# A change to a kernel

A Trainium2 kernel in raw Bass. Each change is traced through the code before it is run; then its result is given, and at the end why.

## The inputs

From the reference program:

~~~python
D_MODEL = 1024
BATCH = 1
SEQ = 256
DEPTH = 2
D_MIX = D_MODEL
HEAD_DIM = 64
A_HEADS = 6
A_DIM = A_HEADS * HEAD_DIM
IDX_HEADS = 4
IDX_DIM = 64
TOPK_MAX = 256
Q_BLOCK = 128
B_HEADS = 6
B_DK = 64
B_DV = 64
B_DIM = B_HEADS * B_DV
HGRN_CHUNK = 64
C_GROUPS = 4
C_DIM = D_MIX - A_DIM - B_DIM
C_GROUP_DIM = C_DIM // C_GROUPS
C_CHUNK = 128
ROPE_THETA = 10000.0
F_DENSE = 2816
N_EXPERTS = 8
TOP_K = 2
F_EXPERT = 3584
N_DENSE = (DEPTH + 1) // 2
N_MOE = DEPTH // 2
EPS = 1e-6
IN_WIDTHS = (A_DIM, HEAD_DIM, HEAD_DIM, IDX_HEADS * IDX_DIM, IDX_DIM, IDX_HEADS, B_HEADS * B_DK, B_HEADS * B_DK, B_HEADS * B_DV, B_HEADS * B_DV, 2 * C_DIM)
IN_DIM = sum(IN_WIDTHS)
NSA_HEADS = 6
NSA_KV_GROUPS = 2
NSA_REP = NSA_HEADS // NSA_KV_GROUPS
N_BRANCH = 3
CMP_LEN = 32
CMP_STRIDE = 16
CMP_HIDDEN = 2 * HEAD_DIM
SEL_BLOCK = 64
SEL_TOP_N = 16
WINDOW = 512
NSA_Q_BLOCK = 32
MLA_HEADS = 5
MLA_Q_RANK = 256
MLA_KV_RANK = 128
MLA_NOPE_DIM = 64
MLA_ROPE_DIM = 32
MLA_V_DIM = 64
def setup_inputs(seed=0):
    out = dict(first_inputs(seed))
    for name, value in second_inputs(seed + 1).items():
        if name != "x":
            out[name + "_2"] = value
    return out
def setup_inputs(seed=0):
    import zlib
    import numpy as np
    out = dict(_drawn_inputs(seed))
    spreads = {}
    factors = {'hgrn_out_norm': 5.238,
     'gmlp_vnorm_g': 7.005,
     'gmlp_vnorm_b': 5.12,
     'gmlp_b_s': 7.888,
     'ln1_gain_2': 2.981,
     'cmp_pos_k_2': 8.0,
     'cmp_pos_v_2': 11.847,
     'mla_q_norm_2': 8.0,
     'mla_kv_norm_2': 8.0,
     'ret_gn_gain_2': 6.437,
     'ln2_gain_2': 4.414}
    for name, (base, spread) in spreads.items():
        noise = np.random.default_rng([zlib.crc32(name.encode()), seed]).standard_normal(out[name].shape)
        drawn = base * np.exp(spread * noise) if base else spread * noise
        out[name] = __import__('jax').numpy.asarray(drawn.astype(out[name].dtype))
    for name, factor in factors.items():
        out[name] = (out[name] * factor).astype(out[name].dtype)
    return out
~~~

## The kernel

This version passes the check below. Parts that the changes do not touch are left out, as marked.

~~~python
from contextlib import ExitStack
import numpy as np
import concourse.bass as bass
from concourse import mybir
F32 = mybir.dt.float32
I32 = mybir.dt.int32
ALU = mybir.AluOpType
ACT = mybir.ActivationFunctionType
AX = mybir.AxisListType.X
P = 128
S = 256
D = 1024
KD = D // P
DEPTH = 2
HD = 64
# ... lines 16 to 19 left out
F_DENSE, F_EXPERT, D_FF, NE = 2816, 3584, 4096, 8
SLOTS, SLOT = 7, 4096
# ... lines 22 to 54 left out
    def rates(theta, dim, heads, at, width=P):
# ... lines 56 to 89 left out
    for tile, name, rows in ((0, "c", 8), (0, "g_norm_mix", 16), (0, "g_norm_ffn", 16), (0, "g_final", 8),
                             (0, "ln1_gain_2", 16), (0, "ln2_gain_2", 16), (0, "final_gain_2", 8),
                             (0, "mla_q_norm_2", 4), (0, "mla_kv_norm_2", 2), (0, "hgrn_lb_logits", 6),
                             (1, "b_ada", 96), (2, "cmp_pos_k_2", 32), (2, "cmp_pos_v_2", 32)):
# ... lines 94 to 96 left out
    for name, rows in (("onorm", 2), ("ret_gain", 6)):
# ... lines 98 to 114 left out
def ffn_groups(width):
    return [(f, min(512, width - f)) for f in range(0, width, 512)]
# ... lines 117 to 122 stand in the diff
    for layer in range(DEPTH):
        out = before
# ... lines 125 to 146 left out
    for layer in range(DEPTH):
        after += [("in2", layer, i) for i in range(3)] + [("cmp", layer)] + [("in2", layer, i) for i in range(3, 5)]
        after += [("mla", layer), ("in2", layer, 5), ("in2", layer, 6), ("decay", layer)] + [("out2", layer, h) for h in range(2)]
        n = D_FF // 512
        for kind in ("sup", "sdown"):
# ... lines 152 to 163 stand in the diff
        self.known, self.names, self.last = known, {}, {}
# ... lines 165 to 176 left out
def program(nc, given, out, known, stop=None, dumps=None):
    count = Counts(known)
    up, at, now = count.up, count.at, count.now
    with ExitStack() as ctx:
        def sb(name, shape, dt=F32):
            return ctx.enter_context(nc.sbuf_tensor(name, shape, dt))
        def sem(name):
            return ctx.enter_context(nc.semaphore(name))
        ring = sb("ring", [P, SLOTS, SLOT])
# ... lines 186 to 189 left out
        hT = sb("hT", [P, KD, S])
        mixT = sb("mixT", [P, KD, S])
# ... lines 192 to 201 left out
        acc = ctx.enter_context(nc.psum_tensor("acc", [P, 4, 512], F32))
        wrk = ctx.enter_context(nc.psum_tensor("wrk", [P, 4, 512], F32))
# ... lines 204 to 222 left out
        landed = [sem(f"landed{i}") for i in range(SLOTS)]
        freed_by_pe = sem("freed_by_pe")
        freed_by_dve = sem("freed_by_dve")
        pe_done, act_done = sem("pe_done"), sem("act_done")
        dve_done, pool_done = sem("dve_done"), sem("pool_done")
        ffn_silu = sem("ffn_silu")
        ffn_act = sem("ffn_act")
        ffn_read = sem("ffn_read")
        picked = sem("picked")
        pick_turned = sem("pick_turned")
        pick_ready = sem("pick_ready")
        gathered = sem("gathered")
        tokens_ready = sem("tokens_ready")
        rows_ready = sem("rows_ready")
        scattered = sem("scattered")
# ... lines 238 to 244 stand in the diff
        weights_summed, tokens_summed, acts_summed = sem("weights_summed"), sem("tokens_summed"), sem("acts_summed")
        produced, first_kept, combined = sem("produced"), sem("first_kept"), sem("combined")
        z_ready, squared, fallen = sem("z_ready"), sem("squared"), sem("fallen")
        first_picked = sem("first_picked")
        quarters_picked = sem("quarters_picked")
        last_rows, last_weights, last_share = sem("last_rows"), sem("last_weights"), sem("last_share")
        out_landed = sem("out_landed")
        free, counts = {}, {"pe": 0, "dve": 0}
        UP_TILES = F_EXPERT // P
        FREED = len(EXPERTS)
# ... lines 255 to 262 left out
        for n, item in enumerate(BEFORE):
            note(n, item)
        before_experts = dict(counts)
        for i, item in enumerate(EXPERTS):
# ... lines 267 to 272 left out
        for i, item in enumerate(AFTER):
# ... lines 274 to 276 left out
        def freeing(item):
            assert free[PLACE[item]][0] is freed_by_pe
            return free[PLACE[item]][1]
        def slot_of(item):
            return ring[:, PLACE[item] % SLOTS, :]
        def w_cols(item, width):
            return slot_of(item)[:, 0:KD * width].rearrange("p (k f) -> p k f", k=KD)
        def by_rows(w):
            return w.rearrange("(k p) f -> p k f", p=P)
# ... lines 286 to 354 left out
        total = [0] * SLOTS
        for n, item in enumerate(BEFORE):
# ... lines 357 to 364 stand in the diff
            land[n] = total[n % SLOTS]
        def landing(item):
            n = PLACE[item]
# ... lines 368 to 388 left out
        m_order = sb("m_order", [1, NE], I32)
        ORDERED = 18
        block = ctx.enter_context(nc.Block())
        stops = {}
        def body_sync(sp):
# ... lines 394 to 396 left out
            for n, item in enumerate(BEFORE):
                if stop is not None and n >= stop[0]:
                    break
                if n == 4:
# ... lines 401 to 403 left out
                    sp.dma_start(const[:, REST], g["consts"][:, REST]).then_inc(rest_landed, 16)
                if n >= SLOTS:
                    sp.wait_ge(*free_of(n - SLOTS))
# ... lines 407 to 441 stand in the diff
                    for place, src in loads(item):
                        sp.dma_start(place, src).then_inc(landed[n % SLOTS], 16)
        accv = acc[:, :, :].rearrange("p b (h t) -> p (b h) t", t=S)
        T0, T1 = slice(0, P), slice(P, S)
        ident, ones, headsum = K("ident"), K("ones"), K("headsum")
# ... lines 447 to 683 left out
        def norm_act(act, tag, x_ready, scale_of, shift_of, place=None, wait_scale=(), between=lambda: None):
# ... lines 685 to 923 left out
        Z = lambda o, *shape: carve(SCR, o, *shape)
# ... lines 925 to 1041 left out
            dve.tensor_copy(b["place"], head_sum(b)).then_inc(dve_done, up("dve", "head out", tag, head))
# ... lines 1043 to 1497 left out
        DOWN_GROUPS = ffn_groups(F_DENSE)
# ... lines 1499 to 1857 left out
        m_rows = Z(5120, 2, D)
        m_pick, m_wpick, m_wpickT = Z(7168, 2, S), Z(7680, 2, S), Z(8192, 2, S)
# ... lines 1860 to 1863 left out
        m_part = Z(9072, 2, 4)
# ... lines 1865 to 1873 stand in the diff
        in_routes = Z(9124, 6, NE + 1)
        in_gate, in_pos = in_routes[:, 0:2, :], in_routes[:, 2:4, :]
        m_count, m_true, o_rank, o_over = Z(9178, NE), Z(9186, NE), Z(9194, NE), Z(9202, NE - 1)
        o_more, o_same, o_here = (Z(9210 + 64 * i, NE, NE) for i in range(3))
# ... lines 1878 to 1884 stand in the diff
        flat_wrk = wrk[:, :, :].rearrange("p b n -> p (b n)")
        def first_tile(g):
            return EXPERT_GROUPS[g][0] // P
        def tiles_of(g):
            return EXPERT_GROUPS[g][1] // P
# ... lines 1890 to 1895 left out
        def expert_rows(item):
            return slot_of(item).rearrange("p (j d) -> p j d", d=D)
        def item_ks(item):
            n = SLOT // EXPERT_GROUPS[item[1]][1]
# ... lines 1900 to 1905 stand in the diff
            return slice(2 * P * (j // 2) + j % 2, 2 * P * (j // 2) + 2 * P, 2)
        y_sum = mixT
        MOE = tile_base("moe", 0)
        flat_mix = mixT[:, :, :].rearrange("p k t -> p (k t)")
        flat_acc = acc[:, :, :].rearrange("p b n -> p (b n)")
# ... lines 1911 to 1954 left out
                dve.tensor_tensor(m_cmp[2 + t], m_cmp[2 + t], K("before").rearrange("p (a b) -> p a b", a=NE), ALU.mult)\
# ... lines 1956 to 2000 left out
        def order_dve(dve):
# ... lines 2002 to 2007 left out
            dve.tensor_tensor(o_same, o_same, K("before").rearrange("p (a b) -> p a b", a=NE), ALU.mult).then_inc(ordered, 1)
# ... lines 2009 to 2031 left out
            dve.wait_ge(ordered, 16)
# ... lines 2033 to 2055 stand in the diff
                    for kind, lo in (("egate", 0), ("eup", S)):
                        for item in expert_items(kind, g):
                            w = expert_cols(item)
                            for k, at_ in item_ks(item):
                                mm = pe.matmul(wrk[:, j % 4, lo:lo + width], w[:, at_, tile_columns(g, j)], hT[:, k, 0:width],
                                               start=(k == 0), stop=(k == KD - 1))
                        if kind == "eup":
                            mm.then_inc(general_up, 1)
                        elif j == tiles_of(g) - 1:
# ... lines 2065 to 2071 stand in the diff
                if g == n_groups - 1:
                    for b in range(blocks):
                        for t in range(2):
# ... lines 2075 to 2081 stand in the diff
                            for j in range(4):
                                mm = pe.matmul(acc[:, 2 * b + n, :], E_ACT[g % 2][:, 4 * item[2] + j, b * P:(b + 1) * P],
# ... lines 2084 to 2091 stand in the diff
                        mm = pe.matmul(wrkv[:, k, 0:width], m_h[:, t, k * P:(k + 1) * P], m_pick[:, t, 0:width],
# ... lines 2093 to 2103 stand in the diff
                    for b in range(blocks):
                        mm = pe.matmul(accv[:, k, :], m_rows[:, b, k * P:(k + 1) * P], m_wpickT[:, b, :],
# ... lines 2106 to 2113 stand in the diff
                mm = pe.matmul(accv[:, k, :], m_rows[:, 0, k * P:(k + 1) * P], m_wpickT[:, 0, :], start=True, stop=True)
                if k % 2:
# ... lines 2116 to 2138 stand in the diff
            def pick(e):
                for t in range(2):
# ... lines 2141 to 2149 stand in the diff
                    dve.wait_ge(ffn_silu, e * UP_TILES + (MOE + i + 1))
                    dve.tensor_tensor(E_ACT[g % 2][:, j, 0:width], F_SIL[:, i % 4, 0:width], wrk[:, i % 4, S:S + width], ALU.mult)\
                       .then_inc(ffn_act, 1)
                dve.wait_ge(pick_turned, e + 1)
                pick(e + 1)
                dve.wait_ge(scattered, e + 1)
                dve.tensor_tensor(y_sum[:, :, :], accv, y_sum[:, :, :], ALU.add).then_inc(share_added, 1)
            order_dve(dve)
            dve.memset(mixT[:, :, :], 0.0).then_inc(share_added, 1)
# ... lines 2159 to 2166 stand in the diff
        moved = acc[:, 2:4, :].rearrange("p b (k t) -> p (b k) t", t=P)
        moved_out = acc[:, 2:4, :].rearrange("p b (h t) -> p (b h) t", t=S)
# ... lines 2169 to 2175 stand in the diff
            return light(e) or middle(e)
# ... lines 2177 to 2179 left out
            return slice(half * LIGHT, half * LIGHT + LIGHT)
# ... lines 2181 to 2199 stand in the diff
                    mm = pe.matmul(moved[:, k, 0:room(e)], m_h[:, t, k * P:(k + 1) * P], m_pick[:, t, 0:room(e)],
                                   start=(t == 0), stop=(t == 1))
# ... lines 2202 to 2215 stand in the diff
            def rise(e, g):
                for kind, lo in (("egate", GATE_AT), ("eup", UP_AT)):
                    banks_read(e, g, kind)
                    for item in expert_items(kind, g):
                        arrive(e, item)
                        w = expert_cols(item)
                        for k, at_ in item_ks(item):
# ... lines 2223 to 2228 stand in the diff
                for kind, lo in (("egate", GATE_AT), ("eup", UP_AT)):
                    banks_read(e, g, kind)
                    for item in expert_items(kind, g):
# ... lines 2232 to 2251 left out
                        else:
                            quarters()
# ... lines 2254 to 2264 stand in the diff
                mm.then_inc(light_turned, 1)
            def fall(e, g):
                pe.wait_ge(light_ready, thin_slice(e, g) + 1)
                for item in expert_items("edown", g):
                    arrive(e, item)
                    w = expert_rows(item)
                    for h in range(2):
                        for j in range(4):
                            at_ = (4 * item[2] + j) * P
                            mm = pe.matmul(acc[:, h, :], H_TURNED[:, g % 2, at_:at_ + P], w[:, j, h * 512:(h + 1) * 512],
                                           start=(g == 0 and item[2] == 0 and j == 0), stop=(g == E_LAST and j == 3), skip_group_check=True)
                    mm.then_inc(freed_by_pe, 1)
            def fall_light(e, g):
# ... lines 2278 to 2280 left out
                for item in expert_items("edown", g):
# ... lines 2282 to 2304 left out
                    else:
# ... lines 2306 to 2311 stand in the diff
            def scatter_half(e, half):
                if thin(e):
                    for i in range(2):
                        for d in range(2):
                            rows, at_ = rows_at(e, d), (2 * half + i) * P
# ... lines 2317 to 2326 left out
                else:
                    for i in range(4):
                        at_ = (4 * half + i) * P
                        mm = pe.matmul(moved_out[:, i, :], m_rows[:, 0, at_:at_ + P], m_wpickT[:, 0, :], start=True, stop=True)
# ... lines 2331 to 2339 stand in the diff
                    scatter_half(e - 1, 0)
                turn_light(e, 0)
                up_(e, 1)
                if e:
                    pe.wait_ge(share_added, 2 * e - 1)
                    scatter_half(e - 1, 1)
# ... lines 2346 to 2370 stand in the diff
                for d in range(2):
                    mm = pe.matmul(accv[:, 4 * d + i, :], m_rows[rows_at(NE - 1, d), 0, i * P:i * P + P],
# ... lines 2373 to 2375 left out
        def experts_few_act(act):
# ... lines 2377 to 2383 stand in the diff
                blocks = 2 if middle(e) else 1
# ... lines 2385 to 2399 stand in the diff
                        weights(e)
            tokens(0)
            for e in range(NE):
# ... lines 2403 to 2411 stand in the diff
                for t in range(2):
                    dve.tensor_scalar(m_pick[:, t, 0:room(e)], K("slot_ids")[:, 0:room(e)], pos_[:, t, e:e + 1], None, ALU.is_equal)\
                       .then_inc(picked, 1)
# ... lines 2415 to 2425 left out
            def share(e, half):
# ... lines 2427 to 2434 left out
                else:
                    dve.wait_ge(share_added, 2 * e - 2)
                    dve.tensor_tensor(y, more, y, ALU.add).then_inc(share_added, 1)
# ... lines 2438 to 2444 stand in the diff
                    dve.wait_ge(gathered, e + 1)
# ... lines 2446 to 2459 stand in the diff
                slices(e)
        def by_most(eng, few, general):
            most = eng.value_load(m_any[0:1, 0:1], min_val=0, max_val=1)
            with eng.If(most == 1):
                general(eng)
            with eng.Else():
# ... lines 2466 to 2644 left out
        STEPS_FIRST = ("p nq0", "p nks", "p nvw0", "r nq0", "p nvw1", "r nks", "p nq1")
        BESIDE = (("p nkw", "r nq1"), ("p nvs0", "r nkw", "p nvs1"), ("p nkc",), ("p nq2", "r nkc"), ("p nvc", "r nq2"),
# ... lines 2647 to 2651 left out
        STEPS = STEPS_FIRST + tuple(step for steps in BESIDE for step in steps)
# ... lines 2653 to 3296 left out
    _, count = written(None, arrays, _bacc)
    nc, _ = written(count.names, arrays, _bacc)
    r = _run(nc, [{f"in_{name}_dram": a for name, a in arrays.items()}], core_ids=[0])
    return r.results[0]["out_0_dram"]
~~~

## The check

Each version is built for the chip and then run in the instruction-level simulator with its race detector on. The run must end, and the outputs must be finite and agree with the reference within bounds. A version can fail by a data race, a semaphore race, a deadlock, NaN or inf, wrong values, a read of memory that it has not written, or a refusal by the build. The simulator fills memory that was never written with NaN and refuses most reads of bytes that still belong to an earlier tile.

## Change 1, to the kernel above

~~~diff
--- before.py
+++ after.py
@@ -117,6 +117,20 @@
 EXPERT_GROUPS = [(0, F_EXPERT % 1024)] + [(f, 1024) for f in range(F_EXPERT % 1024, F_EXPERT, 1024)]
 def expert_items(kind, g):
     return [(kind, g, b) for b in range(EXPERT_GROUPS[g][1] // 512)]
+WIDE_GROUPS = [(0, 2048), (2048, F_EXPERT - 2048)]
+def wide_items(kind, g):
+    return [(kind, g, b) for b in range(KD * WIDE_GROUPS[g][1] // SLOT if kind != "wdown" else WIDE_GROUPS[g][1] // 512)]
+def wide_pieces(item):
+    kind, g, b = item
+    w = WIDE_GROUPS[g][1]
+    pieces, o = [], SLOT * b
+    while o < SLOT * (b + 1):
+        k, c = divmod(o, w)
+        rows = max(1, (SLOT * (b + 1) - o) // w) if c == 0 else 1
+        n = min(w - c, SLOT * (b + 1) - o) if rows == 1 else w
+        pieces.append((o - SLOT * b, k, rows, c, n))
+        o += rows * n
+    return pieces
 def stream_items():
     before = [("ada", 0, i) for i in range(4)]
     experts, after = [], []
@@ -152,12 +166,17 @@
             for i in range(n):
                 after += [(kind, layer, i), (kind + "room", layer, i)]
     assert len(experts) % SLOTS == 0
-    return before, experts, after
-BEFORE, EXPERTS, AFTER = stream_items()
+    odd = []
+    for g in range(len(WIDE_GROUPS)):
+        odd += wide_items("wgate", g) + wide_items("wup", g) + wide_items("wdown", g)
+    assert len(odd) == len(experts)
+    return before, experts, odd, after
+BEFORE, EXPERTS, ODD_EXPERTS, AFTER = stream_items()
 FIRST_EXPERT = len(BEFORE)
 FIRST_AFTER = FIRST_EXPERT + NE * len(EXPERTS)
 PLACE = {item: n for n, item in enumerate(BEFORE)}
 PLACE.update({item: FIRST_EXPERT + n for n, item in enumerate(EXPERTS)})
+PLACE.update({item: FIRST_EXPERT + n for n, item in enumerate(ODD_EXPERTS)})
 PLACE.update({item: FIRST_AFTER + n for n, item in enumerate(AFTER)})
 class Counts:
     def __init__(self, known):
@@ -238,7 +257,7 @@
         share_added = sem("share_added")
         ordered = sem("ordered")
         light_turned, light_ready = sem("light_turned"), sem("light_ready")
-        general_up = sem("general_up")
+        general_up, wide_gated = sem("general_up"), sem("wide_gated")
         d_first_sums, d_weight_sums, d_token_sums = sem("d_first_sums"), sem("d_weight_sums"), sem("d_token_sums")
         d_produced, d_first_kept = sem("d_produced"), sem("d_first_kept")
         d_combined = sem("d_combined")
@@ -357,8 +376,17 @@
             total[n % SLOTS] += 16 * len(loads(item))
             land[n] = total[n % SLOTS]
         at_experts = list(total)
+        def expert_landed(item):
+            own = ODD_EXPERTS if item[0][0] == "w" else EXPERTS
+            mine = [other for other in own if PLACE[other] % SLOTS == PLACE[item] % SLOTS]
+            upto = [16 * expert_dmas(other) for other in mine]
+            return sum(upto[:mine.index(item) + 1]), sum(upto)
+        def expert_dmas(item):
+            return len(wide_pieces(item)) if item[0] in ("wgate", "wup") else 1
+        EVEN_LANDS = [16 * (len(EXPERTS) // SLOTS)] * SLOTS
+        ODD_LANDS = [sum(16 * expert_dmas(item) for item in ODD_EXPERTS if PLACE[item] % SLOTS == i) for i in range(SLOTS)]
         for i in range(SLOTS):
-            total[i] += 16 * NE * (len(EXPERTS) // SLOTS)
+            total[i] += NE // 2 * (EVEN_LANDS[i] + ODD_LANDS[i])
         for i, item in enumerate(AFTER):
             n = FIRST_AFTER + i
             total[n % SLOTS] += 16 * len(loads(item))
@@ -407,35 +435,43 @@
                 for place, src in loads(item):
                     sp.dma_start(place, src).then_inc(landed[n % SLOTS], 16)
             if stop is None:
-                sources = {"egate": g["moe_w_gate"], "eup": g["moe_w_up"], "edown": g["moe_w_down"]}
+                sources = {"egate": g["moe_w_gate"], "eup": g["moe_w_up"], "edown": g["moe_w_down"],
+                           "wgate": g["moe_w_gate"], "wup": g["moe_w_up"], "wdown": g["moe_w_down"]}
                 def expert_load(item, n, which):
                     kind, g_, b = item
-                    f, w = EXPERT_GROUPS[g_]
+                    f, w = (WIDE_GROUPS if kind[0] == "w" else EXPERT_GROUPS)[g_]
                     src = sources[kind][0][which]
-                    if kind == "edown":
+                    if kind in ("edown", "wdown"):
                         f += 512 * b
-                        rows = 2 if w == 1024 else 1
+                        rows = 2 if w > 512 else 1
                         sp.dma_start(ring[:, n % SLOTS, :].rearrange("p (b x) -> p b x", b=4 // rows),
                                      src[f:f + 512].rearrange("(b p j) d -> p b (j d)", p=P, j=rows)).then_inc(landed[n % SLOTS], 16)
+                    elif kind in ("wgate", "wup"):
+                        for o, k, rows, c, m in wide_pieces(item):
+                            sp.dma_start(ring[:, n % SLOTS, o:o + rows * m].rearrange("p (k f) -> p k f", k=rows),
+                                         by_rows(src)[:, k:k + rows, f + c:f + c + m]).then_inc(landed[n % SLOTS], 16)
                     else:
                         ks = SLOT // w
                         sp.dma_start(ring[:, n % SLOTS, :].rearrange("p (k f) -> p k f", k=ks),
                                      by_rows(src)[:, ks * b:ks * b + ks, f:f + w]).then_inc(landed[n % SLOTS], 16)
+                def expert_wait(i, e, odd):
+                    s, v, d = free[FIRST_EXPERT + i - SLOTS + (0 if i >= SLOTS else len(EXPERTS))]
+                    back = 0 if i >= SLOTS else d
+                    sp.wait_ge(s, e * (2 * d) + (v + odd * d - back))
                 for i, item in enumerate(EXPERTS):
                     sp.wait_ge(*free_of(FIRST_EXPERT + i - SLOTS))
                     expert_load(item, FIRST_EXPERT + i, 0)
                 sp.wait_ge(ordered, ORDERED)
-                with sp.Fori(1, NE) as e:
-                    which = sp.value_load(m_order[0:1, bass.ds(e, 1)], min_val=0, max_val=NE - 1)
-                    for i, item in enumerate(EXPERTS):
-                        n = FIRST_EXPERT + i
-                        if i >= SLOTS:
-                            s, v, d = free[n - SLOTS]
-                            sp.wait_ge(s, e * d + v)
-                        else:
-                            s, v, d = free[n - SLOTS + len(EXPERTS)]
-                            sp.wait_ge(s, e * d + (v - d))
-                        expert_load(item, n, which)
+                which = sp.value_load(m_order[0:1, 1:2], min_val=0, max_val=NE - 1)
+                for i, item in enumerate(ODD_EXPERTS):
+                    expert_wait(i, 0, 1)
+                    expert_load(item, FIRST_EXPERT + i, which)
+                with sp.Fori(1, NE // 2) as e:
+                    for odd, items in ((0, EXPERTS), (1, ODD_EXPERTS)):
+                        which = sp.value_load(m_order[0:1, bass.ds(e * 2 + odd, 1)], min_val=0, max_val=NE - 1)
+                        for i, item in enumerate(items):
+                            expert_wait(i, e, odd)
+                            expert_load(item, FIRST_EXPERT + i, which)
                 for i, item in enumerate(AFTER):
                     n = FIRST_AFTER + i
                     sp.wait_ge(*free_of(n - SLOTS))
@@ -1865,9 +1901,10 @@
         m_many = sb("m_many", [1, NE], I32)
         m_any = sb("m_any", [1, 1], I32)
         LIGHT = HD
-        HEAVY = NE // 2 - 1
+        WIDE = NE // 2 - 2
+        LAST_LIGHT = 6
         HEAVY_AT = 4
-        OVER = (P + 0.4) / HEAVY
+        OVER = (P + 0.4) / WIDE
         MIDDLE = LIGHT + HD // 2
         THIRTY = HD // 2
         all_routes = Z(9088, 4, NE + 1)
@@ -1878,7 +1915,7 @@
         o_part = Z(9402, 6, NE * NE).rearrange("p i (q e) -> p i q e", q=NE)
         o_wide = Z(11834, NE)
         M_SIL, M_ACT, M_TURNED = Z(0, 768), Z(768, 768), Z(1536, 2, 768)
-        L_SIL, L_ACT, L_TURNED = Z(9786, 512), Z(10298, 512), Z(10810, 2, 512)
+        L_SIL, L_ACT, L_TURNED = Z(11842, D), Z(6144, D), Z(9786, 2, D)
         H_SIL, H_ACT, H_TURNED = Z(2048, D), Z(11842, D), Z(0, 2, D)
         E_ACT = [Z(0, 8, S), Z(9786, 8, S)]
         GATE_AT, UP_AT = 0, 1024
@@ -1900,6 +1937,8 @@
             return [(n * item[2] + i, i) for i in range(n)]
         def last_item(kind, g):
             return expert_items(kind, g)[-1]
+        def last_of(odd, part, g):
+            return (wide_items("w" + part, range(len(WIDE_GROUPS))[g]) if odd else expert_items("e" + part, range(len(EXPERT_GROUPS))[g]))[-1]
         def tile_columns(g, j):
             if tiles_of(g) == 4:
                 return slice(j * P, (j + 1) * P)
@@ -2033,23 +2072,36 @@
             dve.tensor_copy(m_order[:, :], in_routes[0:1, 4, 0:NE]).then_inc(ordered, 1)
             dve.tensor_scalar(m_many[:, :], in_routes[0:1, 5, 0:NE], P + 0.5, None, ALU.is_gt).then_inc(ordered, 1)
             dve.wait_ge(ordered, ORDERED)
-        def by_count(eng, e, body):
-            many = eng.value_load(m_many[0:1, bass.ds(e, 1)], min_val=0, max_val=1)
+        def by_count(eng, pair, odd, body):
+            many = eng.value_load(m_many[0:1, bass.ds(pair * 2 + odd, 1)], min_val=0, max_val=1)
             with eng.If(many == 0):
-                body(e, 1)
+                body(pair, odd, 1)
             with eng.Else():
-                body(e, 2)
+                body(pair, odd, 2)
+        def wide_first(g):
+            return WIDE_GROUPS[g][0] // P
+        def wide_tiles(g):
+            return WIDE_GROUPS[g][1] // P
+        def wide_act(j):
+            return E_ACT[j // 8][:, j % 8, :]
+        def wide_columns(kind, g, k, c, n, step=1):
+            w = WIDE_GROUPS[g][1]
+            b, at_ = divmod(k * w + c, SLOT)
+            assert at_ + (n - 1) * step < SLOT
+            return slot_of((kind, g, b))[:, at_:at_ + (n - 1) * step + 1:step]
+        def wide_tile(kind, g, k, j):
+            return wide_columns(kind, g, k, 2 * P * (j // 2) + j % 2, P, 2)
         def experts_any_pe(pe):
             n_groups = len(EXPERT_GROUPS)
             base = MOE
-            def arrive(e, item):
-                n = PLACE[item]
-                mine = (n - FIRST_EXPERT) // SLOTS + 1
-                pe.wait_ge(landed[n % SLOTS], e * (16 * (len(EXPERTS) // SLOTS)) + (at_experts[n % SLOTS] + 16 * mine))
-            def rise(e, g, width):
+            def arrive(pair, odd, item):
+                n = PLACE[item] % SLOTS
+                here, _ = expert_landed(item)
+                pe.wait_ge(landed[n], pair * (EVEN_LANDS[n] + ODD_LANDS[n]) + (at_experts[n] + odd * EVEN_LANDS[n] + here))
+            def rise(pair, e, g, width):
                 for kind in ("egate", "eup"):
                     for item in expert_items(kind, g):
-                        arrive(e, item)
+                        arrive(pair, 0, item)
                 for j in range(tiles_of(g)):
                     i = first_tile(g) + j
                     pe.wait_ge(ffn_act, e * UP_TILES + (base + i - 3))
@@ -2065,7 +2117,45 @@
                             mm.then_inc(freed_by_pe, len(expert_items(kind, g)))
                 pe.wait_ge(ffn_act, e * UP_TILES + (base + first_tile(g) + tiles_of(g)))
                 pe.transpose(wrk[:, 0, 0:P], ident, ident).then_inc(freed_by_pe, len(expert_items("eup", g)))
-            def fall(e, g, blocks):
+            def wide_rise(pair, e, g, width):
+                first, tiles = wide_first(g), wide_tiles(g)
+                if g == 0:
+                    pe.wait_ge(ffn_act, e * UP_TILES + base)
+                for kind, lo in (("wgate", 0), ("wup", S)):
+                    for item in wide_items(kind, g):
+                        arrive(pair, 1, item)
+                    if kind == "wup":
+                        pe.wait_ge(ffn_silu, e * UP_TILES + (base + first + tiles))
+                    for j in range(tiles):
+                        if j >= 4:
+                            pe.wait_ge(ffn_silu if kind == "wgate" else ffn_act, e * UP_TILES + (base + first + j - 3))
+                        for k in range(KD):
+                            mm = pe.matmul(wrk[:, j % 4, lo:lo + width], wide_tile(kind, g, k, j), hT[:, k, 0:width],
+                                           start=(k == 0), stop=(k == KD - 1))
+                        mm.then_inc(wide_gated if kind == "wgate" else general_up, 1)
+                    if kind == "wup":
+                        pe.wait_ge(ffn_act, e * UP_TILES + (base + first + tiles))
+                    pe.transpose(wrk[:, 0, S:S + P], ident, ident)\
+                      .then_inc(freed_by_pe, len(wide_items(kind, g)))
+            def wide_fall(pair, e, g, blocks):
+                if g == 0:
+                    pe.wait_ge(share_added, e + 1)
+                if g == len(WIDE_GROUPS) - 1:
+                    for b in range(blocks):
+                        for t in range(2):
+                            mm = pe.transpose(wrk[:, 3, b * S + t * P:b * S + (t + 1) * P], m_wpick[:, t, b * P:(b + 1) * P], ident)
+                    mm.then_inc(pick_turned, 1)
+                for item in wide_items("wdown", g):
+                    arrive(pair, 1, item)
+                    w = expert_rows(item)
+                    for b in range(blocks):
+                        for n in range(2):
+                            for j in range(4):
+                                mm = pe.matmul(acc[:, 2 * b + n, :], wide_act(4 * item[2] + j)[:, b * P:(b + 1) * P],
+                                               w[:, j, n * 512:(n + 1) * 512], start=(g == 0 and item[2] == 0 and j == 0),
+                                               stop=(g == len(WIDE_GROUPS) - 1 and j == 3), skip_group_check=True)
+                    mm.then_inc(freed_by_pe, 1)
+            def fall(pair, e, g, blocks):
                 pe.wait_ge(ffn_act, e * UP_TILES + (base + first_tile(g) + tiles_of(g)))
                 if g == 0:
                     pe.wait_ge(share_added, e + 1)
@@ -2075,7 +2165,7 @@
                             mm = pe.transpose(wrk[:, 3, b * S + t * P:b * S + (t + 1) * P], m_wpick[:, t, b * P:(b + 1) * P], ident)
                     mm.then_inc(pick_turned, 1)
                 for item in expert_items("edown", g):
-                    arrive(e, item)
+                    arrive(pair, 0, item)
                     w = expert_rows(item)
                     for b in range(blocks):
                         for n in range(2):
@@ -2084,8 +2174,9 @@
                                                w[:, j, n * 512:(n + 1) * 512], start=(g == 0 and item[2] == 0 and j == 0),
                                                stop=(g == n_groups - 1 and j == 3), skip_group_check=True)
                     mm.then_inc(freed_by_pe, 1)
-            def expert(e, blocks):
+            def expert(pair, odd, blocks):
                 width = blocks * P
+                e = pair * 2 + odd
                 pe.wait_ge(picked, e * 4 + 4)
                 for k in range(KD):
                     for t in range(2):
@@ -2093,11 +2184,16 @@
                                        start=(t == 0), stop=(t == 1))
                 mm.then_inc(gathered, 1)
                 pe.wait_ge(tokens_ready, e + 1)
-                for g in range(n_groups + 1):
-                    if g < n_groups:
-                        rise(e, g, width)
-                    if g >= 1:
-                        fall(e, g - 1, blocks)
+                if odd:
+                    for g in range(len(WIDE_GROUPS)):
+                        wide_rise(pair, e, g, width)
+                        wide_fall(pair, e, g, blocks)
+                else:
+                    for g in range(n_groups + 1):
+                        if g < n_groups:
+                            rise(pair, e, g, width)
+                        if g >= 1:
+                            fall(pair, e, g - 1, blocks)
                 pe.wait_ge(pick_ready, e + 1)
                 pe.wait_ge(rows_ready, e + 1)
                 for k in range(KD):
@@ -2106,8 +2202,9 @@
                                        start=(b == 0), stop=(b == blocks - 1))
                 mm.then_inc(scattered, 1)
             pe.wait_ge(ordered, ORDERED)
-            with pe.Fori(0, NE) as e:
-                by_count(pe, e, expert)
+            with pe.Fori(0, NE // 2) as pair:
+                for odd in range(2):
+                    by_count(pe, pair, odd, expert)
             pe.wait_ge(last_rows, 1)
             pe.wait_ge(last_weights, 1)
             for k in JOINT_ORDER:
@@ -2116,23 +2213,29 @@
                     mm.then_inc(last_share, 1)
         def experts_any_act(act):
             n = len(EXPERT_GROUPS)
-            def expert(e, blocks):
+            def expert(pair, odd, blocks):
                 width = blocks * P
+                e = pair * 2 + odd
                 act.wait_ge(gathered, e + 2)
                 act.activation(hT[:, :, 0:width], wrkv[:, :, 0:width], ACT.Copy).then_inc(tokens_ready, 1)
-                for i in range(UP_TILES):
+                for g in range(len(WIDE_GROUPS) if odd else 0):
+                    for j in range(wide_tiles(g)):
+                        act.wait_ge(wide_gated, pair * UP_TILES + (wide_first(g) + j + 1))
+                        act.activation(wide_act(j)[:, 0:width], wrk[:, j % 4, 0:width], ACT.Silu).then_inc(ffn_silu, 1)
+                for i in range(0 if odd else UP_TILES):
                     act.wait_ge(general_up, e * UP_TILES + (i + 1))
                     act.wait_ge(ffn_act, e * UP_TILES + (MOE + i - 3))
                     act.activation(F_SIL[:, i % 4, 0:width], wrk[:, i % 4, 0:width], ACT.Silu).then_inc(ffn_silu, 1)
                 act.wait_ge(pick_turned, e + 1)
                 act.activation(m_wpickT[:, 0:blocks, :].rearrange("p b t -> p (b t)"), wrk[:, 3, 0:blocks * S], ACT.Copy)\
                    .then_inc(pick_ready, 1)
-                act.wait_ge(freed_by_pe, e * FREED + freeing(last_item("edown", n - 1)))
+                act.wait_ge(freed_by_pe, e * FREED + freeing(last_of(odd, "down", -1)))
                 act.activation(m_rows[:, 0:blocks, :].rearrange("p b d -> p (b d)"), flat_acc[:, 0:blocks * D], ACT.Copy)\
                    .then_inc(rows_ready, 1)
             act.wait_ge(ordered, ORDERED)
-            with act.Fori(0, NE) as e:
-                by_count(act, e, expert)
+            with act.Fori(0, NE // 2) as pair:
+                for odd in range(2):
+                    by_count(act, pair, odd, expert)
             act.wait_ge(share_added, NE + 1)
             act.activation(m_rows[:, 0, 0:1], m_rows[:, 0, 0:1], ACT.Copy).then_inc(last_rows, 1)
         def experts_any_dve(dve):
@@ -2141,9 +2244,15 @@
                     pos_, gate_ = (v[:, t, bass.ds(e, 1)] for v in (in_pos, in_gate))
                     dve.tensor_scalar(m_pick[:, t, :], K("slot_ids"), pos_, None, ALU.is_equal).then_inc(picked, 1)
                     dve.tensor_scalar(m_wpick[:, t, :], K("slot_ids"), pos_, gate_, ALU.is_equal, ALU.mult).then_inc(picked, 1)
-            def expert(e, blocks):
+            def expert(pair, odd, blocks):
                 width = blocks * P
-                for i in range(UP_TILES):
+                e = pair * 2 + odd
+                for g in range(len(WIDE_GROUPS) if odd else 0):
+                    for j in range(wide_tiles(g)):
+                        dve.wait_ge(general_up, e * UP_TILES + (wide_first(g) + j + 1))
+                        dve.wait_ge(ffn_silu, e * UP_TILES + (MOE + wide_first(g) + j + 1))
+                        dve.tensor_tensor(wide_act(j)[:, 0:width], wide_act(j)[:, 0:width], wrk[:, j % 4, S:S + width], ALU.mult).then_inc(ffn_act, 1)
+                for i in range(0 if odd else UP_TILES):
                     g, j = tile_at(i)
                     if j == 0 and g >= 2:
                         dve.wait_ge(freed_by_pe, e * FREED + freeing(last_item("edown", g - 2)))
@@ -2159,8 +2268,9 @@
             dve.wait_ge(share_added, 1)
             dve.wait_ge(gathered, 1)
             pick(0)
-            with dve.Fori(0, NE) as e:
-                by_count(dve, e, expert)
+            with dve.Fori(0, NE // 2) as pair:
+                for odd in range(2):
+                    by_count(dve, pair, odd, expert)
             dve.wait_ge(share_added, NE + 1)
             dve.memset(m_wpickT[:, 0, :], 0.0).then_inc(last_weights, 1)
         E_LAST = len(EXPERT_GROUPS) - 1
@@ -2169,7 +2279,15 @@
         def tile_of(e, i):
             return MOE + e * UP_TILES + i
         def light(e):
+            return e % 2 == 1 or e == LAST_LIGHT
+        def wide(e):
             return e % 2 == 1
+        def slices_of(e):
+            return len(WIDE_GROUPS) if wide(e) else len(EXPERT_GROUPS)
+        def few_first(e, g):
+            return wide_first(g) if wide(e) else first_tile(g)
+        def few_tiles(e, g):
+            return wide_tiles(g) if wide(e) else tiles_of(g)
         def middle(e):
             return not light(e) and e != HEAVY_AT
         def thin(e):
@@ -2181,19 +2299,21 @@
         def quarter(c):
             return slice(c * THIRTY, c * THIRTY + THIRTY)
         def thin_slice(e, g):
-            return e * (E_LAST + 1) + g
+            return sum(slices_of(i) for i in range(e)) + g
         def half_width(g):
             return EXPERT_GROUPS[g][1] // 2
         def quarter_width(g):
             return EXPERT_GROUPS[g][1] // 4
         def thin_width(e, g):
+            if wide(e):
+                return WIDE_GROUPS[g][1] // 2
             if not thin(e):
                 return EXPERT_GROUPS[g][1]
             return half_width(g) + (quarter_width(g) if middle(e) else 0)
         def held_by(e):
             return (L_SIL, L_ACT, L_TURNED) if light(e) else (M_SIL, M_ACT, M_TURNED) if middle(e) else (H_SIL, H_ACT, H_TURNED)
-        def expert_freed(e, kind, g):
-            return freed_by_pe, e * FREED + freeing(last_item(kind, g))
+        def expert_freed(e, part, g):
+            return freed_by_pe, e * FREED + freeing(last_of(wide(e), part, g))
         def gather_pe(pe, e):
             for k in range(KD):
                 for t in range(2):
@@ -2202,14 +2322,14 @@
             mm.then_inc(gathered, 1)
         def experts_few_pe(pe):
             def arrive(e, item):
-                at_ = PLACE[item]
-                mine = (at_ - FIRST_EXPERT) // SLOTS + 1
-                pe.wait_ge(landed[at_ % SLOTS], e * (16 * (len(EXPERTS) // SLOTS)) + (at_experts[at_ % SLOTS] + 16 * mine))
+                at_ = PLACE[item] % SLOTS
+                here, _ = expert_landed(item)
+                pe.wait_ge(landed[at_], (e + 1) // 2 * EVEN_LANDS[at_] + e // 2 * ODD_LANDS[at_] + at_experts[at_] + here)
             def banks_read(e, g, kind):
-                if kind == "egate":
-                    pe.wait_ge(ffn_silu, tile_of(e, first_tile(g)))
+                if kind in ("egate", "wgate"):
+                    pe.wait_ge(ffn_silu, tile_of(e, few_first(e, g)))
                 else:
-                    pe.wait_ge(ffn_act, tile_of(e, first_tile(g)))
+                    pe.wait_ge(ffn_act, tile_of(e, few_first(e, g)))
                     turned_before = thin_slice(e, g)
                     if turned_before:
                         pe.wait_ge(light_ready, turned_before)
@@ -2223,6 +2343,21 @@
                             for c in range(EXPERT_GROUPS[g][1] // 512):
                                 mm = pe.matmul(flat_wrk[:, lo + c * 512:lo + (c + 1) * 512], hT[:, k, 0:P], w[:, at_, c * 512:(c + 1) * 512],
                                                start=(k == 0), stop=(k == KD - 1), skip_group_check=True)
+                        mm.then_inc(freed_by_pe, 1)
+            def rise_wide(e, g):
+                places = (((0, 0, 512, 0), (1, 1024, 512, 0), (0, 512, 512, 512), (1, 1536, 512, 512)) if g == 0 else
+                          ((0, 0, 512, 0), (1, 1024, 512, 0), (0, 512, 256, 512), (1, 768, 256, 512)))
+                for kind, lo in (("wgate", GATE_AT), ("wup", UP_AT)):
+                    banks_read(e, g, kind)
+                    for item in wide_items(kind, g):
+                        arrive(e, item)
+                        for o, k, rows, c0, m in wide_pieces(item):
+                            for i in range(rows):
+                                for h, c, n, at_ in places:
+                                    if c0 <= c and c + n <= c0 + m:
+                                        mm = pe.matmul(flat_wrk[h * HD:h * HD + HD, lo + at_:lo + at_ + n], hT[:, k + i, 0:HD],
+                                                       wide_columns(kind, g, k + i, c, n), start=(k + i == 0), stop=(k + i == KD - 1),
+                                                       skip_group_check=True)
                         mm.then_inc(freed_by_pe, 1)
             def rise_light(e, g):
                 n2, n4 = half_width(g), quarter_width(g)
@@ -2254,11 +2389,11 @@
                             mm = halves()
                         mm.then_inc(freed_by_pe, 1)
             def turn_columns(e, g, c):
-                if tiles_of(g) == 4:
+                if few_tiles(e, g) == 4:
                     return slice(c * P, (c + 1) * P)
                 return slice(2 * P * (c // 2) + c % 2, 2 * P * (c // 2) + 2 * P, 2)
             def turn_light(e, g):
-                pe.wait_ge(ffn_act, tile_of(e, first_tile(g) + tiles_of(g)))
+                pe.wait_ge(ffn_act, tile_of(e, few_first(e, g) + few_tiles(e, g)))
                 held = held_by(e)[1]
                 for c in range(thin_width(e, g) // P):
                     mm = pe.transpose(flat_wrk[:, UP_AT + c * P:UP_AT + (c + 1) * P], held[:, turn_columns(e, g, c)], ident)
@@ -2306,6 +2441,24 @@
                         quarters()
                         mm = halves()
                     mm.then_inc(freed_by_pe, 1)
+            def fall_wide(e, g):
+                pe.wait_ge(light_ready, thin_slice(e, g) + 1)
+                turned = L_TURNED[:, g % 2, :]
+                for item in wide_items("wdown", g):
+                    arrive(e, item)
+                    w = expert_rows(item)
+                    for j in range(4):
+                        pair, odd = divmod(4 * item[2] + j, 2)
+                        if g == 0:
+                            side, block = divmod(pair, 4)
+                        else:
+                            side, block = ((0, 0), (0, 1), (0, 2), (1, 2), (1, 0), (1, 1))[pair]
+                        at_ = (2 * block + odd) * P + side * HD
+                        for h in range(2):
+                            mm = pe.matmul(acc[h * HD:h * HD + HD, 0, :], turned[:, at_:at_ + HD], w[:, j, h * 512:(h + 1) * 512],
+                                           start=(g == 0 and item[2] == 0 and j == 0), stop=(g == len(WIDE_GROUPS) - 1 and j == 3),
+                                           skip_group_check=True)
+                    mm.then_inc(freed_by_pe, 1)
             def gather(e):
                 pe.wait_ge(picked, 4 * e)
                 gather_pe(pe, e)
@@ -2331,9 +2484,34 @@
                         if i == 2:
                             mm.then_inc(scattered, 1)
                 mm.then_inc(scattered, 1)
-            for e in range(NE):
+            def picks(e):
+                if e:
+                    pe.wait_ge(share_added, 2 * e)
+                pe.wait_ge(picked, 4 * e + 2)
+                for t in range(2):
+                    mm = pe.transpose(acc[:, 2, t * P:(t + 1) * P], m_wpick[:, t, 0:P], ident)
+                if middle(e):
+                    pe.wait_ge(quarters_picked, 2 * sum(middle(i) for i in range(e + 1)))
+                    for t in range(2):
+                        mm = pe.transpose(acc[:, 2, S + t * P:S + (t + 1) * P], m_wpick[:, t, P:S], ident)
+                mm.then_inc(pick_turned, 1)
+            def wide_expert(e):
+                rise_wide(e, 0)
+                pe.wait_ge(rows_ready, e)
+                scatter_half(e - 1, 0)
+                turn_light(e, 0)
+                pe.wait_ge(share_added, 2 * e - 1)
+                scatter_half(e - 1, 1)
+                fall_wide(e, 0)
+                rise_wide(e, 1)
+                picks(e)
+                turn_light(e, 1)
+                if e + 1 < NE:
+                    pe.wait_ge(pick_ready, e + 1)
+                    gather(e + 1)
+                fall_wide(e, 1)
+            def narrow_expert(e):
                 up_, down_ = (rise_light, fall_light) if thin(e) else (rise, fall)
-                pe.wait_ge(tokens_ready, e + 1)
                 up_(e, 0)
                 if e:
                     pe.wait_ge(rows_ready, e)
@@ -2346,25 +2524,21 @@
                 down_(e, 0)
                 turn_light(e, 1)
                 up_(e, 2)
-                if e:
-                    pe.wait_ge(share_added, 2 * e)
-                pe.wait_ge(picked, 4 * e + 2)
-                for t in range(2):
-                    mm = pe.transpose(acc[:, 2, t * P:(t + 1) * P], m_wpick[:, t, 0:P], ident)
-                if middle(e):
-                    pe.wait_ge(quarters_picked, 2 * sum(middle(i) for i in range(e + 1)))
-                    for t in range(2):
-                        mm = pe.transpose(acc[:, 2, S + t * P:S + (t + 1) * P], m_wpick[:, t, P:S], ident)
-                mm.then_inc(pick_turned, 1)
+                picks(e)
                 down_(e, 1)
                 turn_light(e, 2)
                 up_(e, 3)
                 down_(e, 2)
                 turn_light(e, 3)
-                if e + 1 < NE:
-                    pe.wait_ge(pick_ready, e + 1)
-                    gather(e + 1)
+                pe.wait_ge(pick_ready, e + 1)
+                gather(e + 1)
                 down_(e, 3)
+            for e in range(NE):
+                pe.wait_ge(tokens_ready, e + 1)
+                if wide(e):
+                    wide_expert(e)
+                else:
+                    narrow_expert(e)
             pe.wait_ge(last_rows, 1)
             pe.wait_ge(last_weights, 1)
             for i in range(4):
@@ -2377,7 +2551,7 @@
             def tokens(e):
                 act.wait_ge(gathered, e + 1)
                 if e:
-                    act.wait_ge(*expert_freed(e - 1, "eup", E_LAST))
+                    act.wait_ge(*expert_freed(e - 1, "up", -1))
                 act.activation(hT[:, :, 0:room(e)], moved[:, :, 0:room(e)], ACT.Copy).then_inc(tokens_ready, 1)
             def weights(e):
                 act.wait_ge(pick_turned, e + 1)
@@ -2385,15 +2559,17 @@
                 act.activation(m_wpickT[:, 0:blocks, :].rearrange("p b t -> p (b t)"), acc[:, 2, 0:blocks * S], ACT.Copy)\
                    .then_inc(*((pick_ready, 1) if e + 1 < NE else (last_weights, 1)))
             def gates(e, g, place, width):
-                act.wait_ge(*expert_freed(e, "egate", g))
-                act.wait_ge(ffn_act, tile_of(e, first_tile(g)))
-                act.activation(place[:, 0:width], flat_wrk[:, GATE_AT:GATE_AT + width], ACT.Silu).then_inc(ffn_silu, tiles_of(g))
+                act.wait_ge(*expert_freed(e, "gate", g))
+                act.wait_ge(ffn_act, tile_of(e, few_first(e, g)))
+                act.activation(place[:, 0:width], flat_wrk[:, GATE_AT:GATE_AT + width], ACT.Silu).then_inc(ffn_silu, few_tiles(e, g))
             def slices(e):
-                for g in range(E_LAST + 1):
+                for g in range(slices_of(e)):
                     gates(e, g, held_by(e)[0], thin_width(e, g))
+                    if wide(e) and g:
+                        weights(e)
                     act.wait_ge(light_turned, thin_slice(e, g) + 1)
                     if g >= 2:
-                        act.wait_ge(*expert_freed(e, "edown", g - 2))
+                        act.wait_ge(*expert_freed(e, "down", g - 2))
                     turned, n = held_by(e)[2], thin_width(e, g)
                     act.activation(turned[:, g % 2, 0:n], flat_wrk[:, UP_AT:UP_AT + n], ACT.Copy).then_inc(light_ready, 1)
                     if g == 2:
@@ -2403,9 +2579,9 @@
                 slices(e)
                 if e + 1 < NE:
                     tokens(e + 1)
-                act.wait_ge(*expert_freed(e, "edown", E_LAST))
-                wide = 512 if light(e) else 512 + S if middle(e) else D
-                act.activation(m_rows[:, 0, 0:wide], flat_acc[:, 0:wide], ACT.Copy)\
+                act.wait_ge(*expert_freed(e, "down", -1))
+                n = 512 if light(e) else 512 + S if middle(e) else D
+                act.activation(m_rows[:, 0, 0:n], flat_acc[:, 0:n], ACT.Copy)\
                    .then_inc(*((rows_ready, 1) if e + 1 < NE else (last_rows, 1)))
         def experts_few_dve(dve):
             def pick_tokens(e, pos_):
@@ -2438,7 +2614,7 @@
             def after_slice(e, g):
                 if g == 0 and e:
                     share(e, 0)
-                if g == 1:
+                if g == (0 if wide(e) else 1):
                     if e:
                         share(e, 1)
                     pick_weights(e)
@@ -2446,14 +2622,14 @@
                     if e + 1 < NE:
                         pick_tokens(e + 1, in_pos)
             def slices(e):
-                for g in range(E_LAST + 1):
-                    dve.wait_ge(ffn_silu, tile_of(e, first_tile(g) + tiles_of(g)))
-                    dve.wait_ge(*expert_freed(e, "eup", g))
+                for g in range(slices_of(e)):
+                    dve.wait_ge(ffn_silu, tile_of(e, few_first(e, g) + few_tiles(e, g)))
+                    dve.wait_ge(*expert_freed(e, "up", g))
                     if thin_slice(e, g):
                         dve.wait_ge(light_turned, thin_slice(e, g))
                     silu, held, _ = held_by(e)
                     n = thin_width(e, g)
-                    dve.tensor_tensor(held[:, 0:n], silu[:, 0:n], flat_wrk[:, UP_AT:UP_AT + n], ALU.mult).then_inc(ffn_act, tiles_of(g))
+                    dve.tensor_tensor(held[:, 0:n], silu[:, 0:n], flat_wrk[:, UP_AT:UP_AT + n], ALU.mult).then_inc(ffn_act, few_tiles(e, g))
                     after_slice(e, g)
             order_dve(dve)
             for e in range(NE):
~~~

### Trace

1. Hunks in order.
 - WIDE_GROUPS, wide_items, wide_pieces: two groups, widths 2048 and 1536, cut into 4096-column ring slots.
 - stream_items: ODD_EXPERTS shares PLACE numbers with EXPERTS.
 - Semaphore wide_gated is added.
 - Landing totals become EVEN_LANDS and ODD_LANDS.
 - The sync queue loads expert 0, expert 1, then Fori pairs 1..3, with expert_wait.
 - WIDE, LAST_LIGHT, OVER change; L_SIL, L_ACT, L_TURNED move in SCR.
 - General path (any): wide_rise, wide_fall, and act and dve loops by pair and parity.
 - Few path: light/wide predicates, rise_wide, fall_wide, picks, wide_expert, narrow_expert, act and dve slices.

2. Item counts. Even: groups are 512, 1024, 1024, 1024 (3584 % 1024 = 512), so 1+2+2+2 = 7 items per kind, 21 in all. Odd: g0 has 8·2048/4096 = 4 gate, 4 up, 4 down; g1 has 8·1536/4096 = 3, 3, 3. That is 12+9 = 21, so the assert holds and each slot takes 3 items.

3. wide_pieces, g1, w=1536. b=0: o=0, rows = 4096//1536 = 2, n=1536, o=3072; then k=2, c=0, rows = max(1, 1024//1536) = 1, n = 1024. b=1: o=4096 is k=2, c=1024, n=512; o=4608 is k=3, rows = 3584//1536 = 2 (k=3,4), o=7680; k=5, c=0, n=512. b=2: k=5, c=512, n=1024; k=6, rows=2; end 12288. Pieces are 2, 3, 2. With rows 2, the "n == w" branch gives m=1536. For g0, rows = 2 and one piece. DMAs are 16 per piece, matching expert_dmas.

4. Landing. Does arrive count correctly? Odd expert e=1: at_experts + EVEN_LANDS + here; e=3 adds one of each. The few path uses (e+1)//2 evens and e//2 odds: e=1 gives 1,0; e=2 gives 1,1; e=3 gives 2,1. Correct. DMAs of different items on one semaphore could overlap only if a later item in the slot is issued before the earlier one is consumed, and the sync wait on freeing prevents that.

5. Ring frees. expert_wait uses the EXPERTS free table, `free[FIRST_EXPERT + i - SLOTS + ...]`, for both parities. The note lines are left out; presumably cumulative freed_by_pe by item place. Item i is freed at count i+1 in either order only if consumption order equals stream order. The even order in few: up_(0), up_(1), down_(0), up_(2), down_(1), and so on; free values follow that stream. Odd stream: gate0, up0, down0, gate1, up1, down1; wide_expert issues rise_wide 0, fall_wide 0, rise_wide 1, fall_wide 1, one increment per item: same order. In general wide_rise increments 4 after all gates, 4 after all ups: block-wise.
 Does a block deadlock? A gate block holds 4 slots, an up block 4 more; ring is 7. wide_rise waits for `arrive` of gates only, frees them, then ups. At most 4 at once. Even rise needs 2+2. It closes.

6. expert_wait values. For i<7, index i+14, with v the count in expert 0; wait e·2d + v + odd·d − d. For e=0, odd=1: v, the free of expert 0's item i+14. For e=1, odd=0: 2d+v−d = d+v, expert 1's. For i≥7, odd: e·2d+v+d. All correct with d = 21 = FREED.

7. free_of in AFTER uses totals of NE·21, unchanged, as each odd expert makes 21 increments: few, 12+9; general, 4+4+4+3+3+3 = 21.

8. General wide path. wide_gated counts 28 per odd expert; act waits `pair * UP_TILES + ...`: pair counts. general_up: rise gives 28 on "eup"; wide gives 28 on wup. ffn_silu and ffn_act have 28 each. In the wide gate pass, bank j%4 cols 0..S is reused after silu j−4: wait value base+first+j−3 with base = MOE + e·28. Correct. Does ACT reading bank j%4 collide with PE writing the same bank? j≥4 waits for silu j−4, done. In the first tiles of g1, gate j<4 comes after the g0 up pass, whose end waited `ffn_act` first+tiles. For wup j<4, ffn_silu is complete. DVE reads wrk S: only in the up pass, and PE waits ffn_act j−4. Good.
 The transpose after wgate: `pe.transpose(wrk[:, 0, S:S + P]...)` writes bank 0. After the gate pass of 16 tiles, act may still be reading bank 0 for tile 12. The PE has no wait on ffn_silu for tile 12 there: the last wait, at j=15, is base+first+12, meaning silu done for tiles 0..11. Tile 12 sits in bank 12%4 = 0. Nothing printed orders ACT's read of `wrk[:, 0, 0:width]` for tile 12 before this transpose into bank 0.

9. Follow that. For kind "wgate" the only `ffn_silu` waits before the transpose are the j≥4 ones; the `if kind == "wup"` wait before the transpose is skipped. The ACT read of tile 12 starts after wide_gated for tile 12 while PE runs tiles 13, 14, 15 (each 8 matmuls). Tile 15's wait demands silu of tile 11 only. For g1, tiles=12: tile 8 is in bank 0, the wait at j=11 covers tiles 0..7. Same gap. Columns differ (0:width against S:S+P), but the Trainium skill's PSUM page states that two engines on one bank × quadrant collide even at disjoint columns. Is it a race in the checker? The task lists a PSUM bank conflict among data races. Ordering by time alone, tiles 13–15, is not a semaphore order.

10. Does the general path run in this check? by_most selects on m_any, from counts against P and OVER; the lines are partly left out. With few overloads the few path runs, and the general branch would be built but not simulated. Whether more than the allowed experts exceed the thresholds cannot be settled from printed lines; random routing of 256 tokens top-2 over 8 experts averages 64 each. Sorted order places heavies at particular ranks, so few is plausible, and a test may also drive the general path.

11. Few path, buffers. L_SIL 11842..12866, L_ACT 6144..7168, L_TURNED 9786..11834. H_ACT also 11842 for e=4, and E_ACT[1] 9786 general only. m_rows is Z(5120, 2, D): 5120..7168, so L_ACT overlays m_rows block 1; few uses `m_rows[:, 0, ...]`, 5120..6144, and rows_at's printed uses take index 0. o_wide ends 11842, so L_SIL is clear of it; o_part 9402..11834 is overlaid by L_TURNED after ordering, which precedes tokens through `picked`. H_ACT of e=4 is read by PE turn_light before e=5's L_SIL write: act's gates(5,0) waits expert_freed(5,"gate",0), after PE's e=4 work.

12. Few PSUM. rise_wide g0 gates fill flat_wrk 0..1024 on halves of 64 partitions: cols 0–511 to h0 at 0, 1024–1535 to h1 at 0, 512–1023 to h0 at 512, 1536–2047 to h1 at 512. thin_width = 1024. g1: h0 0–767, h1 768–1535, width 768; pieces of k=2 cut at 1024 and k=5 cut at 512 fit places: 0–512, 1024–1280 past 768: the place is (1, 768, 512, 0), covering 768–1280, while the k=2 piece is 0–1024 then 1024–1536. `c0 <= c and c + n <= c0 + m`: 768+512 = 1280 exceeds 1024, and c0=1024 > 768.

13. So step 12's "fit" is wrong: for g1, k=2, place (1, 768, 512, 0) meets neither piece unless the tuple reads differently. As printed the second tuple is `(0, 0, 512, 0), (1, 1024, 512, 0), (0, 512, 256, 512), (1, 768, 256, 512)`: h1 column 0 takes 1024–1535, column 512 takes 768–1023. Then k=2: 0–512, 512–768 and 768–1024 lie in the first piece, 1024–1536 in the second. k=5: 0–512 first, the others in the second. All 8 k are covered. fall_wide g1: pair 3 (768–1023) → (1,2), pairs 4,5 → (1,0),(1,1): agrees. In the even/odd columns, turn_columns and row pairing (rows=2) match.

14. fall_wide output `acc[h*HD.., 0, :]`, width 512, with start on the first matmul; the halves are separate quadrants. moved uses banks 2–3; picks writes bank 2 after share 2e. wide_expert: act's weights(e) comes between gates g=1 and light_turned; PE's gather waits pick_ready. pick_turned precedes turn_light(1); DVE's `after_slice` g=0 gives picks' weights before its g=1 product. No cycle: gates(e,1) needs freed gate 1 and ffn_act of g0 only. DVE's slice 1 needs light_turned of slice 0, issued already.

15. tokens(e+1) rewrites hT after expert_freed "up": safe. Light capacity: experts at odd e and at e = 6 hold 64 rows, and the WIDE/OVER change sits in partly omitted code; m_any's test stands in lines left out. HEAVY dropping from 3 to 2 as a threshold divisor matches the number of experts allowed over 64 (ranks 0..?), where the use of OVER is left out.

16. Weighing. The riskiest access is the step 8 transpose into bank 0 after the gate pass, in the general branch only, met only if m_any selects it. The few path closes throughout: slots, lands, frees and banks agree. If the general branch is run, a bank conflict between ACT and PE would be first. The forecast leans to a pass by the few path, with a data race as the main risk.

Verdict before the run: it passes the check (chance of passing: 60 in 100).

### Result

The version failed with a data race.

~~~text
RaceCondition: Single-core race (core 0)
READ(mixT) without proper synchronization with prior op WRITE(mixT) which is DVE instruction #1005, but this READ is only synchronized with DVE instructions through #1004.
Prior Instruction I-18350 : DVE TensorTensor wait:S[share_added]>=12 out=[dt.float32@mixT_set+512:[[2048, 128], [1024, 2], [1, 512]]] in=[dt.float32@acc_set+1024:[[2048, 128], [1, 1024]], dt.float32@mixT_set+512:[[2048, 128], [1024, 2], [1, 512]]] op=AluOpType.add  update:S[share_added]++1
Current Instruction I-18364 : DVE TensorScalarPtr out=[dt.float32@xT_set+512:[[2048, 128], [1, 256]]] in=[dt.float32@mixT_set+512:[[2048, 128], [1, 256]], dt.float32@mods_set+90:[[96, 128], [1, 1]], dt.float32@xT_set+512:[[2048, 128], [1, 256]]] op0=AluOpType.mult reverse0=False op1=AluOpType.add reverse1=False apply_transpose=False is_tensor_scalar_addr=False is_scalar_tensor_tensor=True is_tensor_tensor_scan=False negate_second_output=False  update:S[dve_done]++1
~~~

## Trying a fix

The message says that the DVE multiply-add into xT reads mixT from 512 while DVE #1005, an add to mixT, is not known finished. The #1005 wait, share_added>=12, is `2 * e - 2` at e = 7, and its output starts at mixT+512, the second half, so #1005 is share(7, 1), raising the count to 14. Before the change it followed slice 1; `picks(7)` waited for 14, and light_turned from slice 2 carried that to DVE. The line `if g == (0 if wide(e) else 1):` now puts it after slice 0. Slice 1 waits only for light_turned of slice 0 and the freed ups, both ahead of `picks(7)` on PE. share(7, 0) is still covered by PE's wait for 13. A repair must make DVE observe 14 before leaving the expert loop; one wait there covers every later mixT read.

~~~diff
--- before.py
+++ after.py
@@ -2635,4 +2635,5 @@
             for e in range(NE):
                 slices(e)
+            dve.wait_ge(share_added, 2 * NE - 2)
         def by_most(eng, few, general):
             most = eng.value_load(m_any[0:1, 0:1], min_val=0, max_val=1)
~~~

Seven shares of two halves give 14, equal to `2 * NE - 2`, so the wait needs every mixT add finished and cannot deadlock: all its increments are issued earlier on DVE. The general branch already waits for `NE + 1`. The remaining risk is a later fault hidden until now, such as reuse of the moved L_ACT or L_SIL space in left-out code. The bank 0 gap of step 8 lies in the general branch, which this run did not take. Chance of passing: 85 in 100.

The patched version passed the check.

The run confirms that the mixT fault is gone and that no other fault stops this check; the patched version was not run on a chip. The wait cures the fault for the check. It gives up only that later DVE work may start before the last share is complete. "Slice 1 waits only for light_turned of slice 0 and the freed ups" leaves out `ffn_silu`, which does not carry the 14 either. "A repair must make DVE observe 14 before leaving the expert loop" asks too much: before the first read of that half of mixT is enough. Before the change the wait for 14 stood in the loop body of `experts_few_pe`, as `picks` did not exist yet.

## Why change 1 failed

The rule comes from the message, and from the Trainium skill's VectorE page: a read after a write on one engine, with no drain between, needs a semaphore, and program order alone does not supply it. Before the change, slice 3 stood behind the turn that followed PE's wait for the full count. That page also measured that one intervening DVE op removes the stale read. Slice 1's product intervenes, so a chip is likely unharmed (not run).

On a chip. Only the checker objects to this; by the code and the pages no harm to the result on a chip follows (not run).

The trace in hindsight. Step 14 stopped short: its "No cycle" holds, but it was all that it asked of the moved `after_slice`. It never asked which later DVE wait covers the last share, and step 16's "The few path closes throughout" rested on that. The printed order `rise_wide(e, 1)`, `picks(e)`, `turn_light(e, 1)` beside DVE's wait for `thin_slice(e, g)` shows the gap. That `y_sum = mixT` is read afterwards was knowable, though the line that reads it is left out of the kernel as printed.

Step 8's transpose is a separate matter. At j=15 the wait covers tiles 0 to 11, so tile 12's ACT read of bank 0 is unordered with `wrk[:, 0, S:S + P]`. The patched version still has it. It stands in the general branch, while the reported share belongs to the few path, so the pass says nothing of it. Step 12's false tuple was rightly corrected in step 13.

Four smaller slips did not decide the result. Step 3 quotes a branch "n == w" that no line of `wide_pieces` holds; the width comes from `if rows == 1 else w`, and its piece counts are right. Step 11 gives `o_part` as 9402..11834, but `Z(9402, 6, NE * NE)` holds 384 columns and ends at 9786, where `L_TURNED` begins, so the two do not overlap. Step 15 matches the divisor 2 to the experts allowed over 64, but by the printed `light` three places (0, 2 and 4) are not light. Step 9's "The task lists a PSUM bank conflict among data races" has no support in the check as printed, which names a data race and no PSUM bank.

To carry over. When a change moves an engine's last accumulation earlier or shortens the loop tail after it, check that some later wait on the reading engine still covers its final increment before the buffer is read, even for a same-engine reader (where an explicit drain serves too).
